# A change to a kernel

A Trainium2 kernel in raw Bass for eight cores. Each change is traced through the code before it is run; then its result is given, and at the end why.

## The inputs

From the reference program:

~~~python
D_MODEL = 1024
BATCH = 8
SEQ = 4096
DEPTH = 2
N_META = 16
BLOCK = 128
N_PAD = BLOCK - N_META
NEG_INF = -1e30
FOX_HEADS = 8
FOX_HEAD_DIM = 64
FOX_WIDTH = FOX_HEADS * FOX_HEAD_DIM
MLA_HEADS = 8
MLA_NOPE_DIM = 64
MLA_ROPE_DIM = 32
MLA_V_DIM = 64
MLA_Q_RANK = 384
MLA_KV_RANK = 256
MLA_WIDTH = MLA_HEADS * MLA_V_DIM
ROPE_THETA = 10000.0
N_EXPERTS = 16
N_GROUPS = 4
EXPERTS_PER_GROUP = N_EXPERTS // N_GROUPS
TOP_K = 2
D_EXPERT = 256
LN_EPS = 1e-5
RMS_EPS = 1e-6
ALPHA = (2 * DEPTH) ** 0.25
BETA = (8 * DEPTH) ** -0.25
OFF_FOX_Q = FOX_WIDTH
OFF_FOX_K = OFF_FOX_Q + FOX_WIDTH
OFF_FOX_V = OFF_FOX_K + FOX_WIDTH
OFF_FOX_F = OFF_FOX_V + FOX_HEADS
OFF_MLA_CQ = OFF_FOX_F + MLA_Q_RANK
OFF_MLA_CKV = OFF_MLA_CQ + MLA_KV_RANK
OFF_MLA_KR = OFF_MLA_CKV + MLA_ROPE_DIM
OFF_G_FOX = OFF_MLA_KR + D_MODEL
IN_COLS = OFF_G_FOX + D_MODEL
SPLITS = (OFF_FOX_Q, OFF_FOX_K, OFF_FOX_V, OFF_FOX_F, OFF_MLA_CQ, OFF_MLA_CKV, OFF_MLA_KR, OFF_G_FOX)
def setup_inputs(seed: int = 0) -> dict:
    key = jax.random.key(seed)
    ks = jax.random.split(key, 24)
    f32 = jnp.float32
    nrm = lambda k, shape, scale: jax.random.normal(k, shape, f32) * scale
    gain = lambda k, shape: 1.0 + 0.02 * jax.random.normal(k, shape, f32)
    return {
        "x": jax.random.normal(ks[0], (BATCH, SEQ, D_MODEL), f32),
        "meta_tokens": nrm(ks[1], (N_META, D_MODEL), 1.0),
        "ln_in_g": gain(ks[2], (D_MODEL,)),
        "ln_in_b": nrm(ks[3], (D_MODEL,), 0.02),
        "w_in": nrm(ks[4], (DEPTH, D_MODEL, IN_COLS), D_MODEL ** -0.5),
        "fox_f_bias": 2.0 + nrm(ks[5], (DEPTH, FOX_HEADS), 0.1),
        "fox_w_o": nrm(ks[6], (DEPTH, FOX_WIDTH, D_MODEL), BETA * FOX_WIDTH ** -0.5),
        "mla_q_norm": gain(ks[7], (DEPTH, MLA_Q_RANK)),
        "mla_w_uq": nrm(ks[8], (DEPTH, MLA_Q_RANK, MLA_HEADS * (MLA_NOPE_DIM + MLA_ROPE_DIM)), MLA_Q_RANK ** -0.5),
        "mla_kv_norm": gain(ks[9], (DEPTH, MLA_KV_RANK)),
        "mla_w_ukv": nrm(ks[10], (DEPTH, MLA_KV_RANK, MLA_HEADS * (MLA_NOPE_DIM + MLA_V_DIM)), MLA_KV_RANK ** -0.5),
        "mla_w_o": nrm(ks[11], (DEPTH, MLA_WIDTH, D_MODEL), BETA * MLA_WIDTH ** -0.5),
        "w_out": nrm(ks[12], (DEPTH, D_MODEL, D_MODEL), BETA * D_MODEL ** -0.5),
        "ln1_g": gain(ks[13], (DEPTH, D_MODEL)),
        "ln1_b": nrm(ks[14], (DEPTH, D_MODEL), 0.02),
        "router_w": nrm(ks[15], (D_MODEL, N_EXPERTS), D_MODEL ** -0.5),
        "router_b": nrm(ks[16], (N_EXPERTS,), 0.01),
        "w_gate": nrm(ks[17], (DEPTH, N_EXPERTS, D_MODEL, D_EXPERT), D_MODEL ** -0.5),
        "w_up": nrm(ks[18], (DEPTH, N_EXPERTS, D_MODEL, D_EXPERT), D_MODEL ** -0.5),
        "w_down": nrm(ks[19], (DEPTH, N_EXPERTS, D_EXPERT, D_MODEL), BETA * D_EXPERT ** -0.5),
        "ln2_g": gain(ks[20], (DEPTH, D_MODEL)),
        "ln2_b": nrm(ks[21], (DEPTH, D_MODEL), 0.02),
    }
~~~

## The kernel

This version passes the check below. Parts that the changes do not touch are left out, as marked.

~~~python
import numpy as np
import concourse.bass as bass
import concourse.mybir as mybir
from concourse.bass_utils import run_bass_kernel_spmd
F32 = mybir.dt.float32
BF16 = mybir.dt.bfloat16
I32 = mybir.dt.int32
AF = mybir.ActivationFunctionType
ALU = mybir.AluOpType
AX = mybir.AxisListType
D = 1024
KC = 8
SEQ = 4096
NMETA = 16
NPAD = 112
T = SEQ + 128
NT = T // 128
# ... lines 18 to 21 left out
MT = (2 * T + NE * (MS - 1)) // MS
TP = 4352
XROWS = NE * TP
WROW = 2 * KC * DE + 2 * D
CR_EOFF, CR_KD, CR_THR, CR_IOTA, CR_LT = 0, 16, 32, 49, 49 + MT
CR_N = 49 + MT + 256
IN_COLS = 4264
ALPHA = (2 * DEPTH) ** 0.25
# ... lines 30 to 35 stand in the diff
class Op:
    __slots__ = ("eng", "meth", "args", "kw", "dma", "idx", "marked", "waits", "dsem", "dval", "ticket")
    def __init__(self, eng, meth, args, kw, dma):
        self.eng, self.meth, self.args, self.kw, self.dma = eng, meth, args, kw, dma
# ... lines 40 to 43 left out
class Rec:
    ENGS = ("pe", "act", "dve", "pool", "sp")
    NQ = 12
    def __init__(self):
        self.ops = {e: [] for e in self.ENGS}
        self.state = {}
        self.seen = {e: {p: -1 for p in self.ENGS} for e in self.ENGS}
# ... lines 51 to 54 left out
    def _st(self, key):
        buf, sub = key if isinstance(key, tuple) else (key, None)
        d = self.state.setdefault(buf, {})
        return buf, sub, d
    def _deps(self, reads, writes):
        deps = []
        for key in reads:
            buf, sub, d = self._st(key)
            subs = list(d.keys()) if sub is None else [s for s in (sub, None) if s in d]
            for s in subs:
                if d[s][0] is not None:
                    deps.append(d[s][0])
        for key in writes:
            buf, sub, d = self._st(key)
            subs = list(d.keys()) if sub is None else [s for s in (sub, None) if s in d]
            for s in subs:
                if d[s][0] is not None:
                    deps.append(d[s][0])
                deps.extend(d[s][1])
        return deps
    def _update(self, op, reads, writes):
        for key in reads:
            buf, sub, d = self._st(key)
            if sub is None:
                for s in list(d.keys()):
                    d[s][1].append(op)
                d.setdefault(None, [None, []])
                if op not in d[None][1]:
                    d[None][1].append(op)
            else:
                d.setdefault(sub, [None, []])[1].append(op)
        for key in writes:
            buf, sub, d = self._st(key)
            if sub is None:
# ... lines 89 to 92 left out
    def op(self, eng, meth, *args, r=(), w=(), dma=False, final=False, **kw):
# ... lines 94 to 96 left out
        if self.pending.get(eng):
            o.waits.extend(self.pending[eng])
            self.pending[eng] = []
        for dpo in self._deps(r, w):
            if dpo is o:
                continue
            if dpo.dma:
# ... lines 104 to 107 left out
                o.waits.append(dpo)
            else:
# ... lines 110 to 115 left out
                o.waits.append(dpo)
        if dma:
# ... lines 118 to 122 left out
            if prev > 0 and self.seen_dma[eng].get(o.dsem, 0) < prev:
                self.seen_dma[eng][o.dsem] = prev
                o.waits.append(("dma", o.dsem, prev))
# ... lines 126 to 157 left out
    def replay(self, nc, sems, dsems):
# ... lines 159 to 165 left out
        with nc.Block() as block:
            for e in self.ENGS:
                ops = self.ops[e]
                last = (e == "sp")
# ... lines 170 to 191 left out
class K:
# ... lines 193 to 199 left out
    def dram_in(self, name, shape, dt=F32):
        h = self.nc.dram_tensor(name, list(shape), dt, kind="ExternalInput")
        self.inp[name] = h
        return h.ap()
    def dram_out(self, name, shape, dt=F32):
        return self.nc.dram_tensor(name, list(shape), dt, kind="ExternalOutput").ap()
    def dram(self, name, shape, dt):
        return self.nc.dram_tensor(name, list(shape), dt).ap()
    def sb(self, name, shape, dt):
        return self._at(name, shape, dt, "persist")
    def _at(self, name, shape, dt, region):
# ... lines 211 to 213 left out
        if region == "persist":
            off = self.sb_off
            self.sb_off += nbytes
            assert self.ph_off is None, "persistent alloc after phase alloc"
        else:
            if self.ph_off is None:
                self.ph_off = self.sb_off
            off = self.ph_off
# ... lines 222 to 225 left out
    def psb(self, name, shape, dt):
        return self._at(name, shape, dt, "phase")
# ... lines 228 to 232 left out
    def pe(self, meth, *a, **k):
        return self.R.op("pe", meth, *a, **k)
    def act(self, meth, *a, **k):
        return self.R.op("act", meth, *a, **k)
    def dve(self, meth, *a, **k):
        return self.R.op("dve", meth, *a, **k)
    def pool(self, meth, *a, **k):
        return self.R.op("pool", meth, *a, **k)
    def dma(self, out, in_, r=(), w=(), cast=False, final=False):
        eng = "pool" if cast else "sp"
        return self.R.op(eng, "dma_start", out=out, in_=in_, r=r, w=w, dma=True, final=final)
# ... lines 244 to 253 left out
def setup(k):
    nc = k.nc
    C = Ctx()
    k.C = C
    C.x = k.dram_in("x", [T, D])
    C.ln_in_g = k.dram_in("ln_in_g", [D]); C.ln_in_b = k.dram_in("ln_in_b", [D])
    C.w_in = k.dram_in("w_in", [DEPTH, D, IN_COLS])
    C.fox_f_bias = k.dram_in("fox_f_bias", [DEPTH, 8])
    C.fox_w_o = k.dram_in("fox_w_o", [DEPTH, 512, D])
    C.mla_q_norm = k.dram_in("mla_q_norm", [DEPTH, 384])
    C.mla_w_uq = k.dram_in("mla_w_uq", [DEPTH, 384, 768])
    C.mla_kv_norm = k.dram_in("mla_kv_norm", [DEPTH, 256])
    C.mla_w_ukv = k.dram_in("mla_w_ukv", [DEPTH, 256, 1024])
    C.mla_w_o = k.dram_in("mla_w_o", [DEPTH, 512, D])
    C.w_out = k.dram_in("w_out", [DEPTH, D, D])
    C.ln1_g = k.dram_in("ln1_g", [DEPTH, D]); C.ln1_b = k.dram_in("ln1_b", [DEPTH, D])
    C.router_w = k.dram_in("router_w", [D, NE]); C.router_b = k.dram_in("router_b", [NE])
    C.w_moe = k.dram_in("w_moe", [DEPTH, NE, 128, WROW])
# ... lines 272 to 279 stand in the diff
    C.c_pcol = k.dram_in("c_pcol", [128, 1])
    C.c_ones8 = k.dram_in("c_ones8", [8, T])
    C.c_cs = k.dram_in("c_cs", [128, T])
    C.out = k.dram_out("out", [SEQ, D])
    C.H = [k.dram("Hs%d" % i, [T, D], F32) for i in range(2)]
    C.WB = [k.dram("WB%d" % i, [NE * 128, WROW], BF16) for i in range(DEPTH)]
    C.XG = k.dram("XG", [XROWS, D], BF16)
# ... lines 287 to 294 stand in the diff
    C.identb = k.sb("identb", [128, 128], BF16)
    C.utb = k.sb("utb", [128, 128], BF16)
    C.onesb = k.sb("onesb", [128, 128], BF16)
    C.padcol = k.sb("padcol", [128, 1], F32)
    C.rowm = k.sb("rowm", [128, NT, NE], F32)
    C.gate = k.sb("gate", [128, NT, 2], F32)
    C.yidx = k.sb("yidx", [128, NT, 2], I32)
    C.xrow = k.sb("xrow", [128, NT, 2], I32)
    C.run = k.sb("run", [128, 5, NE], F32)
    C.nhalf = k.sb("nhalf", [128, 2], F32)
    k.pool("memset", C.nhalf[:], -0.5, w=["nhalf"])
    k.pool("memset", C.onesb[:], 1.0, w=["onesb"])
    k.dma(C.utb[:], C.c_ut, w=["utb"], cast=True)
    for row in (64, 65, 66):
        k.dma(C.QTf[:, row, :], C.c_ones8, w=[("QTf", "ones%d" % row)], cast=True)
    k.dma(C.KTf[:, 67, :], C.c_ones8, w=[("KTf", "ones")], cast=True)
    k.dma(C.identb[:], C.c_ident, w=["identb"], cast=True)
    k.dma(C.padcol[:], C.c_padcol, w=["padcol"])
    return C
NLN = 4
def alloc_ln(k, hb=True, n=NLN):
    C = k.C
    C.lnx = [k.psb("lnx%d" % i, [128, D], F32) for i in range(n)]
    C.hb = [k.psb("hb%d" % i, [128, D], BF16) for i in range(n)] if hb else None
    C.lst = [k.psb("lst%d" % i, [128, 12], F32) for i in range(n)]
    C.lmv = [k.psb("lmv%d" % i, [128, 8], F32) for i in range(n)]
    C.gbc = k.psb("gbc", [128, D], F32); C.bbc = k.psb("bbc", [128, D], F32)
    C.ln_pending = []
def load_ln_params(k, g1d, b1d, scale=None):
    C = k.C
# ... lines 325 to 329 left out
def ln_flush(k, keep=0):
    C = k.C
    while len(C.ln_pending) > keep:
        C.ln_pending.pop(0)()
def ln_gen(k, items, emit, scale=1.0):
    C = k.C
# ... lines 336 to 338 left out
    for part in (items[:half], items[half:]):
        for (s, i) in part:
            x, st, mv, X, ST, MV = names(s)
# ... lines 342 to 345 left out
    for (s, i) in items:
        x, st, mv, X, ST, MV = names(s)
# ... lines 348 to 350 left out
    for (s, i) in items:
        x, st, mv, X, ST, MV = names(s)
        k.dve("scalar_tensor_tensor", out=mv[:, 5:6], in0=mv[:, 0:1], scalar=-1.0, in1=mv[:, 4:5],
              op0=ALU.mult, op1=ALU.mult, r=[MV], w=[MV])
    for (s, i) in items:
        x, st, mv, X, ST, MV = names(s)
        k.act("activation", out=x[:], in_=x[:], func=AF.Identity, scale=mv[:, 4:5], bias=mv[:, 5:6], r=[X, MV], w=[X])
    yield
    for (s, i) in items:
        x, st, mv, X, ST, MV = names(s)
        k.dve("tensor_tensor", out=x[:], in0=x[:], in1=C.gbc[:], op=ALU.mult, r=[X, "gbc"], w=[X])
    yield
    for (s, i) in items:
        x, st, mv, X, ST, MV = names(s)
# ... lines 365 to 369 left out
def emit_hT(k, dst, dname):
    C = k.C
    def emit(s, i):
# ... lines 373 to 375 left out
        def deferred():
            bk = 6 + (i % 2)
            pst = C.bank[bk][:].bitcast(BF16)
            for kc in range(KC):
                k.pe("transpose", out=pst[:, kc * 128:(kc + 1) * 128], in_=hb[:, kc * 128:(kc + 1) * 128],
                     identity=C.identb[:], r=[HB, "identb"], w=[("bank", bk)])
# ... lines 382 to 385 left out
def emit_rows(k, dst, dname):
    C = k.C
    def emit(s, i):
        x, X = C.lnx[s], ("lnx", s)
        k.act("activation", out=C.hT[:, i, :, :].rearrange("p k t -> p (k t)"), in_=x[:], func=AF.Copy, scale=1.0 / ALPHA,
# ... lines 391 to 394 left out
    C = k.C
# ... lines 396 to 399 left out
    C = k.C
# ... lines 401 to 403 left out
def load_combine(k, Hin, hin_name, n):
    C = k.C
    yb = [[k.psb("yb%d_%d" % (a, b), [128, D], F32) for b in range(2)] for a in range(n)]
    cnt = [0]
    def load(s, i):
# ... lines 409 to 413 left out
        for j in range(2):
            k.dve("scalar_tensor_tensor", out=C.lnx[s][:], in0=yb[q][j][:], scalar=C.gate[:, i, j:j + 1], in1=C.lnx[s][:],
                  op0=ALU.mult, op1=ALU.add, r=[("yb", (q, j)), ("gate", i // 4), ("lnx", s)], w=[("lnx", s)])
# ... lines 417 to 426 stand in the diff
    k.new_phase()
    win = C.w_in[l].rearrange("(kc p) c -> p kc c", p=128)
    wv = k.psb("wv", [128, KC, 512], BF16)
    wcqf = k.psb("wcqf", [128, KC, 392], BF16)
# ... lines 431 to 437 stand in the diff
    junk = k.psb("junk", [128, 384], BF16)
    cqn = [k.psb("cqn%d" % i, [128, 640], BF16) for i in range(2)]
    gq = k.psb("gq", [128, 8], F32)
    z_all = k.psb("z_all", [128, NT, 8], F32)
# ... lines 442 to 445 left out
    augT = k.psb("augT", [32, T], BF16)
    stg = [k.psb("stg%d" % i, [128, 512], BF16) for i in range(3)]
    rt = [k.psb("rt%d" % i, [128, 512], F32) for i in range(2)]
    lf_all = k.psb("lf_all", [128, NT, 8], F32)
    carry = k.psb("carry", [128, NT, 8], F32)
    aug_all = k.psb("aug_all", [128, NT, 32], F32)
    hb_all = k.psb("hb_all", [128, NT, 8], BF16)
    cs = k.psb("cs", [128, T], F32)
# ... lines 454 to 460 left out
    k.dma(wv[:], win[:, :, OV:OV + 512], w=["wv"], cast=True)
    k.dma(wcqf[:], win[:, :, OF:OF + 392], w=["wcqf"], cast=True)
    k.dma(wckv[:], win[:, :, OCKV:OCKV + 256], w=["wckv"], cast=True)
    k.dma(wkr[:], win[:, :, OKR:OKR + 32], w=["wkr"], cast=True)
    k.dma(fbias[:], bcast_row(C.fox_f_bias[l], 8), w=["fbias"])
    for kc in range(3):
# ... lines 467 to 475 stand in the diff
        s_ = i % 2
        tc = slice(i * 128, (i + 1) * 128)
        b0 = 3 * s_
        for (bk, w_, wn, ncol) in ((b0, wv, "wv", 512), (b0 + 1, wcqf, "wcqf", 392), (b0 + 2, wckv, "wckv", 256)):
            for kc in range(KC):
                k.pe("matmul", C.bank[bk][:, 0:ncol], lhsT=C.hT[:, i, kc, :], rhs=w_[:, kc, :], start=(kc == 0), stop=(kc == KC - 1),
                     r=[("hT", i), wn], w=[("bank", bk)])
    def chain_tile(i):
        s_ = i % 2
        tc = slice(i * 128, (i + 1) * 128)
        b0 = 3 * s_
        bv, ba, bb = C.bank[b0], C.bank[b0 + 1], C.bank[b0 + 2]
# ... lines 488 to 494 stand in the diff
        cq = cqn[s_]; CQ = ("cqn", s_)
        k.dve("tensor_scalar", out=cq[:, 0:384], in0=ba[:, 8:392], scalar1=m[:, 6:7], scalar2=None, op0=ALU.mult, r=[M, ("bank", b0 + 1)], w=[CQ])
        k.dve("tensor_scalar", out=cq[:, 384:640], in0=bb[:, 0:256], scalar1=m[:, 7:8], scalar2=None, op0=ALU.mult, r=[M, ("bank", b0 + 2)], w=[CQ])
        pst = C.bank[6 + s_][:].bitcast(BF16)
        for j in range(5):
            k.pe("transpose", out=pst[:, j * 128:(j + 1) * 128], in_=cq[:, j * 128:(j + 1) * 128], identity=C.identb[:],
                 r=[CQ, "identb"], w=[("bank", 6 + s_)])
        k.act("activation", out=cqnT[:, :, tc], in_=pst[:, 0:384].rearrange("p (k t) -> p k t", k=3), func=AF.Copy,
              r=[("bank", 6 + s_)], w=[("cqnT", i)])
        k.act("activation", out=ckvnT[:, :, tc], in_=pst[:, 384:640].rearrange("p (k t) -> p k t", k=2), func=AF.Copy,
              r=[("bank", 6 + s_)], w=[("ckvnT", i)])
    pend_chain = []
    def stepA_push(i):
        mm_tile(i)
        if pend_chain:
            chain_tile(pend_chain.pop(0))
        pend_chain.append(i)
# ... lines 512 to 519 left out
    for i0 in range(0, NT, NLN):
        tiles = list(range(i0, min(NT, i0 + NLN)))
# ... lines 522 to 562 left out
        bk = 2 + (i0 // 4) % 2
# ... lines 564 to 579 left out
        s_ = c % 2
# ... lines 581 to 585 left out
        for gi, (g0, n) in enumerate(GROUPS):
# ... lines 587 to 598 left out
    for gi, (g0, n) in enumerate(GROUPS):
# ... lines 600 to 624 left out
    for h in range(8):
        for gi, (g0, n) in enumerate(GROUPS):
# ... lines 627 to 629 left out
            for kc in range(3):
                k.pe("matmul", C.bank[bA][0:96, 0:n], lhsT=wuq[:, kc, h * 96:(h + 1) * 96], rhs=cqnT[:, kc, g0:g0 + n], start=(kc == 0), stop=(kc == 2),
                     r=["wuq", "cqnT"], w=[("bank", bA)])
            for kc in range(3):
                k.pe("matmul", C.bank[bB][0:96, 0:n], lhsT=wuqR[:, kc, h * 96:(h + 1) * 96], rhs=cqnT[:, kc, g0:g0 + n], start=(kc == 0), stop=(kc == 2),
                     r=["wuqR", "cqnT"], w=[("bank", bB)])
            for kc in range(2):
                k.pe("matmul", C.bank[bC][0:64, 0:n], lhsT=wukv[:, kc, h * 64:(h + 1) * 64], rhs=ckvnT[:, kc, g0:g0 + n], start=(kc == 0), stop=(kc == 1),
                     r=["wukv", "ckvnT"], w=[("bank", bC)])
            k.act("activation", out=qs[0:64, 0:n], in_=C.bank[bA][0:64, 0:n], func=AF.Copy, r=[("bank", bA)], w=[QS])
            k.dve("tensor_tensor", out=rt[0][64:96, 0:n], in0=C.bank[bA][64:96, 0:n], in1=cs[64:96, g0:g0 + n], op=ALU.mult, r=[("bank", bA), "cs"], w=[("rt", 0)])
            k.dve("tensor_tensor", out=rt[1][64:96, 0:n], in0=C.bank[bB][64:96, 0:n], in1=cs[96:128, g0:g0 + n], op=ALU.mult, r=[("bank", bB), "cs"], w=[("rt", 1)])
            k.dve("tensor_tensor", out=qs[64:96, 0:n], in0=rt[0][64:96, 0:n], in1=rt[1][64:96, 0:n], op=ALU.add, r=[("rt", 0), ("rt", 1)], w=[QS])
            k.dma(C.QTm[h, :, g0:g0 + n], qs[0:96, 0:n], r=[QS], w=[("QTm", (h, gi))])
            ks = stg[cnt % 3]; KS = ("stg", cnt % 3)
            cnt += 1
            k.act("activation", out=ks[0:64, 0:n], in_=C.bank[bC][0:64, 0:n], func=AF.Copy, r=[("bank", bC)], w=[KS])
            k.dma(C.KTm[h, 0:64, g0:g0 + n], ks[0:64, 0:n], r=[KS], w=[("KTm", (h, gi, "n"))])
    for i in range(NT):
        s_ = i % 2
        tc = slice(i * 128, (i + 1) * 128)
        bk = 6 + s_
# ... lines 652 to 771 stand in the diff
    alloc_ln(k, hb=False)
    load_ln_params(k, C.ln1_g[l], C.ln1_b[l], scale=ALPHA)
    rt = Router(k)
    emit = emit_rows(k, Hout, hout_name)
    win = C.w_in[l].rearrange("(kc p) c -> p kc c", p=128)
# ... lines 777 to 784 stand in the diff
    fwo = C.fox_w_o[l].rearrange("(m p) c -> p m c", p=128)
    mwo = C.mla_w_o[l].rearrange("(m p) c -> p m c", p=128)
    for c in range(KC):
        cs_ = slice(c * 128, (c + 1) * 128)
        k.dma(wgf[:, :, cs_], win[:, :, OGF + c * 128:OGF + (c + 1) * 128], w=[("wgf", c)], cast=True)
        k.dma(wgm[:, :, cs_], win[:, :, OGM + c * 128:OGM + (c + 1) * 128], w=[("wgm", c)], cast=True)
        k.dma(wof[:, :, cs_], fwo[:, :, cs_], w=[("wof", c)], cast=True)
        k.dma(wom[:, :, cs_], mwo[:, :, cs_], w=[("wom", c)], cast=True)
# ... lines 793 to 811 stand in the diff
            cc += 1
            cs_ = slice(c * 128, (c + 1) * 128)
            for kc in range(KC):
                k.pe("matmul", C.bank[b0][:, 0:n], lhsT=wgf[:, kc, cs_], rhs=C.hT[:, g0 // 128:(g0 + n) // 128, kc, :], start=(kc == 0), stop=(kc == KC - 1),
                     r=[("wgf", c)] + hk, w=[("bank", b0)])
            for kc in range(KC):
# ... lines 818 to 828 stand in the diff
                  r=[("bank", b0 + 2), ("sg", q_)], w=[("tt", q_)])
            k.dve("tensor_tensor", out=tt[q_ + 1][:, 0:n], in0=C.bank[b0 + 3][:, 0:n], in1=sg[q_ + 1][:, 0:n], op=ALU.mult,
                  r=[("bank", b0 + 3), ("sg", q_ + 1)], w=[("tt", q_ + 1)])
            k.pool("tensor_tensor", out=mT[:, c, 0:n], in0=tt[q_][:, 0:n], in1=tt[q_ + 1][:, 0:n], op=ALU.add,
# ... lines 833 to 836 left out
            if lngen[0] is not None:
                if next(lngen[0], "done") == "done":
                    lngen[0] = None
        if lngen[0] is not None:
# ... lines 841 to 843 left out
        items = list(enumerate(tiles))
        for j in range(max(len(tiles), len(prev))):
            if j < len(tiles):
# ... lines 847 to 849 left out
                for half in range(2):
                    bk = 2 * (j % 2) + half
                    for kc in range(KC):
                        k.pe("matmul", C.bank[bk][:, 0:512], lhsT=mT[:, kc, j * 128:(j + 1) * 128], rhs=wo[:, kc, half * 512:(half + 1) * 512],
                             start=(kc == 0), stop=(kc == KC - 1), r=["mT", "wo"], w=[("bank", bk)])
# ... lines 855 to 860 stand in the diff
                rt.logits(prev[j - 1], j - 1)
        if prev:
            rt.logits(prev[-1], len(prev) - 1)
# ... lines 864 to 870 left out
    for j, i in enumerate(prev):
# ... lines 872 to 876 left out
class Router:
    def __init__(self, k):
        self.k = k
        C = k.C
# ... lines 881 to 889 left out
        self.pend = None
# ... lines 891 to 894 left out
    def transpose(self, i, j):
        k, C = self.k, self.k.C
        bk = 6 + (i % 2)
        pst = C.bank[bk][:].bitcast(BF16)
# ... lines 899 to 905 left out
        k, C = self.k, self.k.C
# ... lines 907 to 910 left out
        k, C = self.k, self.k.C
# ... lines 912 to 937 left out
        self.pend = tiles
# ... lines 939 to 941 left out
        k, C = self.k, self.k.C
# ... lines 943 to 945 left out
    def rank(self):
        if self.pend is None:
            return
        k, C = self.k, self.k.C
        tiles = self.pend
        self.pend = None
        n = len(tiles)
        N = n * NE
        i0, gi = tiles[0], tiles[0] // 4
# ... lines 955 to 985 left out
    C = k.C
# ... lines 987 to 1032 left out
def phase4(k, l):
    C = k.C
# ... lines 1035 to 1048 left out
        s_ = t % NB
        k.gather(xg[s_][:].rearrange("p two k c -> p (two k c)"), xv, xidx[:, t:t + 1], r=["xidx", "XG"], w=[("xg", s_)])
        k.gather(wt[s_][:], C.WB[l], widx[:, t:t + 1], r=["widx", "WB"], w=[("wm", s_)])
    def trans(t):
        s_ = t % NB
        for sub in range(2):
            bk = 6 + sub
            pst = C.bank[bk][:].bitcast(BF16)
# ... lines 1057 to 1065 left out
        s_ = t % NB
        q_ = t % 2
        for (bk, o) in ((0, 0), (1, KC * DE)):
# ... lines 1069 to 1076 left out
    def down(t):
        s_ = t % NB
# ... lines 1079 to 1093 left out
        k.dma(yv[t], ys[q_][:].rearrange("p two d -> p (two d)"), r=[("ys", (q_, 0)), ("ys", (q_, 1))], w=[("YG", t)])
# ... lines 1095 to 1107 left out
def final_ln(k, l, Hin, hin_name):
    C = k.C
# ... lines 1110 to 1114 left out
    for b0 in range(1, NT, 4):
        items = [(((b0 - 1) // 4 % 2) * 4 + j, b0 + j) for j in range(4)]
        for s_, i in items:
            load(s_, i)
        for _ in ln_gen(k, items, emit):
            pass
# ... lines 1121 to 1127 stand in the diff
        else:
            phase1(k, l, C.ln2_g[l - 1], C.ln2_b[l - 1], lambda kk: load_combine(kk, C.H[1], "H1", 2), C.H[0], "H0")
        attention(k, ATT, l)
# ... lines 1131 to 1143 left out
    R.replay(nc, sems, dsems)
def host_consts():
    c = {}
# ... lines 1147 to 1156 stand in the diff
    pos = (np.arange(T) - NPAD).astype(np.float32)
    ang = pos[None, :] * inv[np.arange(128) % 16][:, None]
    cs = np.cos(ang).astype(np.float32)
    sn = np.sin(ang).astype(np.float32)
    sel_sin = ((np.arange(128) // 32) % 2 == 1)[:, None]
    c["c_cs"] = np.where(sel_sin, sn, cs).astype(np.float32)
    c["c_ones8"] = np.ones((8, T), np.float32)
    row = np.zeros(CR_N, np.float32)
    row[CR_EOFF:CR_EOFF + NE] = np.arange(NE) * TP
    ii = np.arange(4)[:, None]; jj = np.arange(4)[None, :]
    row[CR_KD:CR_KD + 16] = np.where(jj > ii, 0.0, np.where(jj < ii, 1e-37, 1.0)).reshape(-1)
    row[CR_THR:CR_THR + 17] = np.arange(17) * MS
    row[CR_IOTA:CR_IOTA + MT] = np.arange(MT)
    row[CR_LT:CR_LT + 256] = (np.arange(NE)[None, :] <= np.arange(NE)[:, None]).reshape(-1)
    c["c_row"] = row
    pcol = np.arange(128, dtype=np.float32)[:, None]
    c["c_pcol"] = pcol
    return c
def make_in_maps(inputs):
    x = np.asarray(inputs["x"], np.float32)
    meta = np.asarray(inputs["meta_tokens"], np.float32)
    shared = {}
    for name in ["ln_in_g", "ln_in_b", "w_in", "fox_f_bias", "fox_w_o", "mla_q_norm", "mla_w_uq",
                 "mla_kv_norm", "mla_w_o", "w_out", "ln1_g", "ln1_b", "router_w", "router_b", "ln2_g", "ln2_b"]:
        shared[name] = np.ascontiguousarray(np.asarray(inputs[name], np.float32))
    wkv = np.asarray(inputs["mla_w_ukv"], np.float32).reshape(DEPTH, 256, 8, 2, 64)
    shared["mla_w_ukv"] = np.ascontiguousarray(
        np.concatenate([wkv[:, :, :, 0, :].reshape(DEPTH, 256, 512), wkv[:, :, :, 1, :].reshape(DEPTH, 256, 512)], axis=2))
    wm = np.empty((DEPTH, NE, 128, WROW), np.float32)
    for o, nm, kc, f in ((0, "w_gate", KC, DE), (KC * DE, "w_up", KC, DE), (2 * KC * DE, "w_down", 2, D)):
# ... lines 1187 to 1209 left out
~~~

## The check

Each version is built for the chip and then run in the instruction-level simulator with its race detector on. The run must end, and the outputs must be finite and agree with the reference within bounds. A version can fail by a data race, a semaphore race, a deadlock, NaN or inf, wrong values, a read of memory that it has not written, or a refusal by the build. The simulator fills memory that was never written with NaN and refuses most reads of bytes that still belong to an earlier tile. The race detector takes semaphore waits and drains, with what follows from them, as order. Queue order serves between TensorE's matmuls and transposes, except in the row-tile case below; on another engine it does not order a compute instruction's write after an earlier compute instruction's read, whatever the distance. It also counts as data races, when nothing orders them, two engines on one PSUM bank and 32-partition quadrant, reads included; two matmuls from different row tiles of one tiling mode into one bank and quadrant; and two Pool instructions in which different Q7 cores both read or both write the same 16 partitions, the cores being counted from each operand's start partition. A wait on an engine's compute instruction covers its earlier compute instructions. Most reads of SBUF or PSUM bytes last written under another tensor's name are refused, padding included.

## Change 1, to the kernel above

~~~diff
--- before.py
+++ after.py
@@ -30,6 +30,7 @@
 LN_EPS = 1e-5
 RMS_EPS = 1e-6
 NEG = -30000.0
+VW = 65
 GROUPS = [(g * 512, min(512, T - g * 512)) for g in range((T + 511) // 512)]
 AGROUPS = [(0, 128)] + [(128 + 512 * g, 512) for g in range(8)]
 OQ, OK_, OV, OF, OCQ, OCKV, OKR, OGF, OGM = 0, 512, 1024, 1536, 1544, 1928, 2184, 2216, 3240
@@ -272,8 +273,6 @@
     C.ln2_g = k.dram_in("ln2_g", [DEPTH, D]); C.ln2_b = k.dram_in("ln2_b", [DEPTH, D])
     C.c_ident = k.dram_in("c_ident", [128, 128])
     C.c_cmask = k.dram_in("c_cmask", [128, 128])
-    C.c_pmask = k.dram_in("c_pmask", [128, 512])
-    C.c_cmask0 = k.dram_in("c_cmask0", [128, 128])
     C.c_ut = k.dram_in("c_ut", [128, 128])
     C.c_padcol = k.dram_in("c_padcol", [128, 1])
     C.c_row = k.dram_in("c_row", [CR_N])
@@ -287,8 +286,8 @@
     C.YG = k.dram("YG", [MT * MS, D], F32)
     C.QTf = k.dram("QTf", [8, 68, T], BF16); C.KTf = k.dram("KTf", [8, 68, T], BF16)
     C.QTm = k.dram("QTm", [8, 96, T], BF16); C.KTm = k.dram("KTm", [8, 96, T], BF16)
-    C.Vf = k.dram("Vf", [8, 128, NT, 128], BF16); C.Vm = k.dram("Vm", [8, 128, NT, 128], BF16)
-    C.OTf = k.dram("OTf", [128, 4, T], BF16); C.OTm = k.dram("OTm", [128, 4, T], BF16)
+    C.Vf = k.dram("Vf", [4, 128, NT, 2 * VW], BF16); C.Vm = k.dram("Vm", [4, 128, NT, 2 * VW], BF16)
+    C.OR = k.dram("OR", [T, D], BF16)
     C.psall = k.ps("psall", [128, 8, 512], F32)
     C.bank = [C.psall[:, i, :] for i in range(8)]
     C.hT = k.sb("hT", [128, NT, KC, 128], BF16)
@@ -417,10 +416,14 @@
     return load
 def evac_v(k, src_bank_ap, vst, s, bankkey, dst_dram, i):
     C = k.C
-    sv = src_bank_ap.rearrange("p (m two d) -> p m two d", two=2, d=64)
-    k.act("activation", out=vst[:, :, 0, 0:64], in_=sv[:, :, 0, :], func=AF.Copy, r=[bankkey], w=[("vst", s)])
-    k.dve("tensor_copy", out=vst[:, :, 1, 64:128], in_=sv[:, :, 1, :], r=[bankkey], w=[("vst", s)])
-    k.dma(dst_dram[:, :, i, :].rearrange("h p d -> p h d"), vst[:].rearrange("p m two d -> p (m two) d"),
+    sv = src_bank_ap.rearrange("p (h d) -> p h d", d=64)
+    if i == 0:
+        k.dve("tensor_scalar", out=vst[:, :, 0:64], in0=sv, scalar1=C.padcol[:, 0:1], scalar2=None, op0=ALU.mult,
+              r=[bankkey, "padcol"], w=[("vst", s)])
+    else:
+        k.act("activation", out=vst[:, 0:4, 0:64], in_=sv[:, 0:4, :], func=AF.Copy, r=[bankkey], w=[("vst", s)])
+        k.dve("tensor_copy", out=vst[:, 4:8, 0:64], in_=sv[:, 4:8, :], r=[bankkey], w=[("vst", s)])
+    k.dma(dst_dram[:, :, i, :].rearrange("m p c -> p m c"), vst[:].rearrange("p (m two) d -> p m (two d)", two=2),
           r=[("vst", s)], w=[("V", i)])
 def phase1(k, l, ln_g, ln_b, make_load, Hout, hout_name):
     C = k.C
@@ -431,7 +434,7 @@
     wckv = k.psb("wckv", [128, KC, 256], BF16)
     wt = [k.psb("wt%d" % i, [128, KC, 128], BF16) for i in range(2)]
     wkr = k.psb("wkr", [128, KC, 32], BF16); wkrR = k.psb("wkrR", [128, KC, 32], BF16)
-    vst = [k.psb("vst%d" % i, [128, 4, 2, 128], BF16) for i in range(2)]
+    vst = [k.psb("vst%d" % i, [128, 8, VW], BF16) for i in range(3)]
     cqnT = k.psb("cqnT", [128, 3, T], BF16); ckvnT = k.psb("ckvnT", [128, 2, T], BF16)
     fbias = k.psb("fbias", [128, 8], F32)
     sm = [k.psb("sm%d" % i, [128, 64], F32) for i in range(2)]
@@ -467,9 +470,10 @@
         k.dma(gq[:, kc:kc + 1], C.mla_q_norm[l][kc * 128:(kc + 1) * 128].rearrange("(p o) -> p o", o=1), w=["gq"])
     for kc in range(2):
         k.dma(gq[:, 4 + kc:5 + kc], C.mla_kv_norm[l][kc * 128:(kc + 1) * 128].rearrange("(p o) -> p o", o=1), w=["gq"])
-    for s_ in range(2):
-        k.pool("memset", vst[s_][:, :, 0, 64:128], 1.0, w=[("vst", s_)])
-        k.pool("memset", vst[s_][:, :, 1, 0:64], 1.0, w=[("vst", s_)])
+    for s_ in range(3):
+        k.pool("memset", vst[s_][:], 1.0, w=[("vst", s_)])
+    k.dve("tensor_scalar", out=vst[2][:], in0=vst[2][:], scalar1=C.padcol[:, 0:1], scalar2=None, op0=ALU.mult,
+          r=["padcol", ("vst", 2)], w=[("vst", 2)])
     k.dve("tensor_scalar", out=wkrR[:, :, 0:16], in0=wkr[:, :, 16:32], scalar1=-1.0, scalar2=None, op0=ALU.mult, r=["wkr"], w=["wkrR"])
     k.dve("tensor_copy", out=wkrR[:, :, 16:32], in_=wkr[:, :, 0:16], r=["wkr"], w=["wkrR"])
     def mm_tile(i):
@@ -488,7 +492,8 @@
         m = sm[s_]; M = ("sm", s_)
         k.act("activation", out=junk[:, 0:384], in_=ba[:, 8:392], func=AF.Square, scale=384 ** -0.5, accum_out=m[:, 0:1], r=[("bank", b0 + 1)], w=[M, "junk"])
         k.act("activation", out=junk[:, 0:256], in_=bb[:, 0:256], func=AF.Square, scale=256 ** -0.5, accum_out=m[:, 1:2], r=[("bank", b0 + 2)], w=[M, "junk"])
-        evac_v(k, bv[:, 0:512], vst[s_], s_, ("bank", b0), C.Vf, i)
+        vs = s_ if i else 2
+        evac_v(k, bv[:, 0:512], vst[vs], vs, ("bank", b0), C.Vf, i)
         k.dve("tensor_tensor", out=z_all[:, i, :], in0=ba[:, 0:8], in1=fbias[:], op=ALU.add, r=[("bank", b0 + 1), "fbias"], w=[("z_all", i)])
         k.pool("tensor_scalar", out=m[:, 2:4], in0=m[:, 0:2], scalar1=1.0, scalar2=RMS_EPS, op0=ALU.mult, op1=ALU.add, r=[M], w=[M])
         k.pool("tensor_tensor", out=m[:, 6:8], in0=m[:, 2:4], in1=C.nhalf[:, 0:2], op=ALU.pow, r=[M, "nhalf"], w=[M])
@@ -652,120 +657,152 @@
         for kc in range(2):
             k.pe("matmul", C.bank[bk][:, 0:512], lhsT=ckvnT[:, kc, tc], rhs=wukv[:, kc, 512:1024], start=(kc == 0), stop=(kc == 1),
                  r=["wukv", ("ckvnT", i)], w=[("bank", bk)])
-        evac_v(k, C.bank[bk][:, 0:512], vst[s_], s_, ("bank", bk), C.Vm, i)
+        vs = s_ if i else 2
+        evac_v(k, C.bank[bk][:, 0:512], vst[vs], vs, ("bank", bk), C.Vm, i)
+def att_units(g0, n):
+    qb0 = g0 // 128
+    nq = n // 128
+    if nq == 1:
+        return [[(j, qb0, 0, 128 * j, True) for j in range(2)]]
+    us = []
+    for kb in range(qb0):
+        for j in range(2):
+            us.append([(j, kb, 0, 0, False)])
+    for j in range(2):
+        us.append([(j, qb0, 0, 0, True)])
+    for j in range(2):
+        us.append([(j, qb0 + 1, 1, 0, True), (j, qb0 + 3, 3, 384, True)])
+    us.append([(j, qb0 + 2, 2, 256 * j, True) for j in range(2)])
+    return us
 def attention(k, calls, l):
     C = k.C
     k.new_phase()
     DKM = max(c[3] for c in calls)
+    NS = 3
     qT = [k.psb("qT%d" % i, [DKM, 2, T], BF16) for i in range(2)]
     kT = [k.psb("kT%d" % i, [DKM, 2, T], BF16) for i in range(2)]
-    vv = [k.psb("vv%d" % i, [128, 2, NT, 128], BF16) for i in range(2)]
-    pb = [k.psb("pb%d" % i, [128, 2, 512], BF16) for i in range(2)]
-    rr = [k.psb("rr%d" % i, [128, 512], F32) for i in range(2)]
-    osb = [k.psb("osb%d" % i, [128, 512], F32) for i in range(2)]
-    pb.append(k.psb("pb2", [128, 2, 512], BF16))
-    ost = [k.psb("ost%d" % i, [128, 512], BF16) for i in range(6)]
+    vv = [k.psb("vv%d" % i, [128, NT, 2 * VW], BF16) for i in range(2)]
+    pb = [k.psb("pb%d" % i, [128, 3, 512], BF16) for i in range(NS)]
+    zr = [k.psb("zr%d" % i, [128, 8], F32) for i in range(3)]
+    ost = [k.psb("ost%d" % i, [128, 4, 2, 64], BF16) for i in range(3)]
     C.cmask = k.psb("cmask", [128, 128], BF16)
-    C.pmask = k.psb("pmask", [128, 512], BF16)
-    C.cmask0 = k.psb("cmask0", [128, 128], BF16)
     k.dma(C.cmask[:], C.c_cmask, w=["cmask"], cast=True)
-    k.dma(C.pmask[:], C.c_pmask, w=["pmask"], cast=True)
-    k.dma(C.cmask0[:], C.c_cmask0, w=["cmask0"], cast=True)
     if l == 0:
         zt = k.psb("zt", [128, D], BF16)
         k.dve("memset", zt[:], 0.0, w=["zt"])
-    ocnt = [0]
-    step = 0
-    pend = []
-    def drain(keep):
-        while len(pend) > keep:
-            f, post = pend.pop(0)
-            f()
-            if post is not None:
-                post()
     NHP = 4 * len(calls)
     def load_pair(hpg, part=None):
-        QT, KT, V, Dk, scale, OT, nm = calls[hpg // 4]
+        QT, KT, V, Dk, scale, co = calls[hpg // 4]
         s_ = hpg % 2
         n_ = 0
         for j in range(2):
             h = 2 * (hpg % 4) + j
             for (dst, src, rk, wk) in ((qT[s_][0:Dk, j, :], QT[h], ["QTf", "QTm"], ("qT", s_)),
-                                       (kT[s_][0:Dk, j, :], KT[h], ["KTf", "KTm"], ("kT", s_)),
-                                       (vv[s_][:, j, :, :], V[h], ["V"], ("vv", s_))):
+                                       (kT[s_][0:Dk, j, :], KT[h], ["KTf", "KTm"], ("kT", s_))):
                 if part is None or part == n_:
                     k.dma(dst, src, r=rk, w=[wk])
                 n_ += 1
+        if part is None or part == n_:
+            k.dma(vv[s_][:], V[hpg % 4], r=["V"], w=[("vv", s_)])
+    ocnt = [0]
+    def post(hpg, gi):
+        g0, n = AGROUPS[gi]
+        nq = n // 128
+        co = calls[hpg // 4][5] + (hpg % 4) * 128
+        oc = ocnt[0] % 3
+        ocnt[0] += 1
+        for j in range(2):
+            o3 = C.bank[6 + j][:, 0:nq * VW].rearrange("p (q c) -> p q c", c=VW)
+            z = zr[oc][:, 4 * j:4 * j + nq]
+            ZK = ("zr", (oc, j))
+            if gi == 0:
+                k.dve("tensor_scalar", out=z, in0=o3[:, :, 64], scalar1=1e-30, scalar2=None, op0=ALU.max, r=[("bank", 6 + j)], w=[ZK])
+                k.dve("reciprocal", out=z, in_=z, r=[ZK], w=[ZK])
+            else:
+                k.dve("reciprocal", out=z, in_=o3[:, :, 64], r=[("bank", 6 + j)], w=[ZK])
+            k.dve("tensor_tensor", out=ost[oc][:, 0:nq, j, :], in0=o3[:, :, 0:64], in1=z.unsqueeze(2).broadcast_to([128, nq, 64]), op=ALU.mult,
+                  r=[("bank", 6 + j), ZK], w=[("ost", (oc, j))])
+        k.dma(C.OR[g0:g0 + n, co:co + 128].rearrange("(q p) c -> p q c", p=128), ost[oc][:, 0:nq].rearrange("p q j d -> p q (j d)"),
+              r=[("ost", (oc, 0)), ("ost", (oc, 1))], w=[("OR", (hpg, gi))])
+    units = []
+    for hpg in range(NHP):
+        for gi, (g0, n) in enumerate(AGROUPS):
+            us = att_units(g0, n)
+            seen = set()
+            for ui, u in enumerate(us):
+                first = []
+                for (j, kb, qt, off, diag) in u:
+                    first.append(j not in seen)
+                    seen.add(j)
+                units.append((hpg, gi, u, first, ui == len(us) - 1, ui == 0))
+    steps = []
+    cur = []
+    for un in units:
+        if cur and (len(cur) == 3 or cur[0][0] // 4 != un[0] // 4 or un[1] == 0 or cur[-1][1] == 0):
+            steps.append(cur)
+            cur = []
+        cur.append(un)
+    steps.append(cur)
+    def background(hpg, gi):
+        if 2 <= gi <= 6 and hpg + 1 < NHP:
+            load_pair(hpg + 1, gi - 2)
+        if gi in (4, 8):
+            e = 2 * hpg + (gi == 8)
+            gate = [("ost", ((ocnt[0] - 1) % 3, 0))]
+            k.dma(C.WB[l][e * 128:(e + 1) * 128, :].rearrange("p (a b) -> (p a) b", b=2048),
+                  C.w_moe[l, e].rearrange("p (a b) -> (p a) b", b=2048), r=gate, w=[("WB", (l, e))], cast=True)
+            if l == 0:
+                k.dma(C.XG[e * TP:(e + 1) * TP, :].rearrange("(p a) d -> p a d", p=128),
+                      zt[:].unsqueeze(1).broadcast_to([128, TP // 128, D]), r=["zt"] + gate, w=[("XG", ("z", e))])
+    def qk(si):
+        st = steps[si]
+        base = 3 * (si % 2)
+        for b, (hpg, gi, u, first, last, newg) in enumerate(st):
+            Dk = calls[hpg // 4][3]
+            s_ = hpg % 2
+            g0, n = AGROUPS[gi]
+            bk = base + b
+            for (j, kb, qt, off, diag) in u:
+                w_ = n - qt * 128 if not (qt == 2) else 256
+                if n == 128:
+                    w_ = 128
+                k.pe("matmul", C.bank[bk][:, off:off + w_], lhsT=kT[s_][0:Dk, j, kb * 128:(kb + 1) * 128],
+                     rhs=qT[s_][0:Dk, j, g0 + qt * 128:g0 + qt * 128 + w_], start=True, stop=not diag,
+                     r=[("kT", s_), ("qT", s_)], w=[("bank", bk)])
+                if diag:
+                    k.pe("matmul", C.bank[bk][:, off:off + 128], lhsT=C.identb[:], rhs=C.cmask[:], start=False, stop=True,
+                         r=["identb", "cmask"], w=[("bank", bk)])
+    def expo(si):
+        st = steps[si]
+        base = 3 * (si % 2)
+        nb = len(st)
+        w_ = 256 if st[0][1] == 0 else 512
+        k.act("activation", out=pb[si % NS][:, 0:nb, 0:w_], in_=C.psall[:, base:base + nb, 0:w_], func=AF.Exp, scale=calls[st[0][0] // 4][4],
+              r=[("bank", base + b) for b in range(nb)], w=[("pb", si % NS)])
+    def pv(si):
+        st = steps[si]
+        for b, (hpg, gi, u, first, last, newg) in enumerate(st):
+            s_ = hpg % 2
+            g0, n = AGROUPS[gi]
+            nq = n // 128
+            qb0 = g0 // 128
+            for (j, kb, qt, off, diag), fst in zip(u, first):
+                for q in range(qt, nq):
+                    c0 = off + (q - qt) * 128
+                    k.pe("matmul", C.bank[6 + j][:, q * VW:(q + 1) * VW], lhsT=pb[si % NS][:, b, c0:c0 + 128],
+                         rhs=vv[s_][:, kb, j * VW:(j + 1) * VW], start=fst and q == qt, stop=(kb == qb0 + q),
+                         r=[("pb", si % NS), ("vv", s_)], w=[("bank", 6 + j)])
+            if last:
+                post(hpg, gi)
+                background(hpg, gi)
     load_pair(0)
-    for hpg in range(NHP):
-        QT, KT, V, Dk, scale, OT, nm = calls[hpg // 4]
-        hp = hpg % 4
-        s_ = hpg % 2
-        for gi, (g0, n) in enumerate(AGROUPS):
-            if 2 <= gi <= 7 and hpg + 1 < NHP:
-                load_pair(hpg + 1, gi - 2)
-            if gi in (4, 8):
-                e = 2 * hpg + (gi == 8)
-                k.dma(C.WB[l][e * 128:(e + 1) * 128, :].rearrange("p (a b) -> (p a) b", b=2048),
-                      C.w_moe[l, e].rearrange("p (a b) -> (p a) b", b=2048),
-                      r=[("ost", (2 * (ocnt[0] - 1)) % 6)], w=[("WB", (l, e))], cast=True)
-                if l == 0:
-                    k.dma(C.XG[e * TP:(e + 1) * TP, :].rearrange("(p a) d -> p a d", p=128),
-                          zt[:].unsqueeze(1).broadcast_to([128, TP // 128, D]),
-                          r=["zt", ("ost", (2 * (ocnt[0] - 1)) % 6)], w=[("XG", ("z", e))])
-            qb0 = g0 // 128
-            nkb = qb0 + n // 128
-            ob = 6
-            def make_pv(pkb, plo, pnn, psl, last, s_=s_):
-                def f():
-                    for j in range(2):
-                        k.pe("matmul", C.bank[ob + j][:, plo:plo + pnn], lhsT=vv[s_][:, j, pkb, :], rhs=pb[psl][:, j, 0:pnn],
-                             start=(pkb == 0), stop=last, r=[("vv", s_), ("pb", psl)], w=[("bank", ob + j)])
-                return f
-            def make_post(hp=hp, gi=gi, g0=g0, n=n, OT=OT, nm=nm):
-                def post():
-                    slots = []
-                    for j in range(2):
-                        r_ = rr[j]; RR = ("rr", j)
-                        if j == 0:
-                            po, pz = slice(0, 64), slice(64, 128)
-                        else:
-                            po, pz = slice(64, 128), slice(0, 64)
-                        k.dve("tensor_copy", out=osb[j][po, 0:n], in_=C.bank[ob + j][po, 0:n], r=[("bank", ob + j)], w=[("osb", j)])
-                        k.dve("tensor_copy", out=r_[po, 0:n], in_=C.bank[ob + j][pz, 0:n], r=[("bank", ob + j)], w=[RR])
-                        slots.append((j, r_, RR, po))
-                    oc = ocnt[0] % 3
-                    ocnt[0] += 1
-                    for (j, r_, RR, po) in slots:
-                        h = 2 * hp + j
-                        os_ = ost[2 * oc + j]; OS = ("ost", 2 * oc + j)
-                        k.dve("reciprocal", out=r_[po, 0:n], in_=r_[po, 0:n], r=[RR], w=[RR])
-                        k.dve("tensor_tensor", out=os_[po, 0:n], in0=osb[j][po, 0:n], in1=r_[po, 0:n], op=ALU.mult, r=[("osb", j), RR], w=[OS])
-                        k.dma(OT[po, hp, g0:g0 + n], os_[po, 0:n], r=[OS], w=[(nm, (h, gi))])
-                return post
-            for kb in range(nkb):
-                lo = max(0, kb * 128 - g0)
-                nn = n - lo
-                sl_ = step % 3
-                step += 1
-                diag = kb >= qb0
-                for j in range(2):
-                    bk = 2 * sl_ + j
-                    k.pe("matmul", C.bank[bk][:, 0:nn], lhsT=kT[s_][0:Dk, j, kb * 128:(kb + 1) * 128], rhs=qT[s_][0:Dk, j, g0 + lo:g0 + n],
-                         start=True, stop=not (diag or kb == 0), r=[("kT", s_), ("qT", s_)], w=[("bank", bk)])
-                    if kb == 0:
-                        k.pe("matmul", C.bank[bk][:, 0:nn], lhsT=C.identb[:], rhs=C.pmask[:, 0:nn], start=False, stop=not diag,
-                             r=["identb", "pmask"], w=[("bank", bk)])
-                    if diag:
-                        cm = C.cmask0 if kb == 0 else C.cmask
-                        k.pe("matmul", C.bank[bk][:, 0:128], lhsT=C.identb[:], rhs=cm[:], start=False, stop=True,
-                             r=["identb", "cmask", "cmask0"], w=[("bank", bk)])
-                k.act("activation", out=pb[sl_][:, :, 0:nn], in_=C.psall[:, 2 * sl_:2 * sl_ + 2, 0:nn], func=AF.Exp, scale=scale,
-                      r=[("bank", 2 * sl_), ("bank", 2 * sl_ + 1)], w=[("pb", sl_)])
-                last = (kb == nkb - 1)
-                pend.append((make_pv(kb, lo, nn, sl_, last), make_post() if last else None))
-                drain(2)
-    drain(0)
+    ns = len(steps)
+    for si in range(ns):
+        qk(si)
+        expo(si)
+        if si >= 1:
+            pv(si - 1)
+    pv(ns - 1)
 def phase3(k, l, Hin, hin_name, Hout, hout_name):
     C = k.C
     k.new_phase()
@@ -777,8 +814,8 @@
     wgf = k.psb("wgf", [128, KC, D], BF16); wgm = k.psb("wgm", [128, KC, D], BF16)
     wof = k.psb("wof", [128, 4, D], BF16); wom = k.psb("wom", [128, 4, D], BF16)
     wo = k.psb("wo", [128, KC, D], BF16)
-    otf = [k.psb("otf%d" % i, [128, 4, 512], BF16) for i in range(2)]
-    otm = [k.psb("otm%d" % i, [128, 4, 512], BF16) for i in range(2)]
+    orow = [k.psb("orow%d" % i, [128, D], BF16) for i in range(4)]
+    oT = k.psb("oT", [128, 8, 512], BF16)
     mT = k.psb("mT", [128, KC, 512], BF16)
     sg = [k.psb("sg%d" % i, [128, 512], BF16) for i in range(4)]
     tt = [k.psb("tt%d" % i, [128, 512], F32) for i in range(4)]
@@ -793,19 +830,26 @@
     k.dma(wo[:], C.w_out[l].rearrange("(kc p) c -> p kc c", p=128), w=["wo"], cast=True)
     cc = 0
     lngen = [None]
-    def load_ot(gi_):
-        g0_, n_ = GROUPS[gi_]
-        k.dma(otf[gi_ % 2][:, :, 0:n_], C.OTf[:, :, g0_:g0_ + n_], r=["OTf"], w=[("otf", gi_ % 2)])
-        k.dma(otm[gi_ % 2][:, :, 0:n_], C.OTm[:, :, g0_:g0_ + n_], r=["OTm"], w=[("otm", gi_ % 2)])
+    def load_or(i):
+        k.dma(orow[i % 4][:], C.OR[i * 128:(i + 1) * 128, :], r=["OR"], w=[("orow", i % 4)])
+    def o_trans(i):
+        pst = C.bank[4][:].bitcast(BF16)
+        for m in range(8):
+            k.pe("transpose", out=pst[:, m * 128:(m + 1) * 128], in_=orow[i % 4][:, m * 128:(m + 1) * 128], identity=C.identb[:],
+                 r=[("orow", i % 4), "identb"], w=[("bank", 4)])
+        k.act("activation", out=oT[:, :, (i % 4) * 128:(i % 4 + 1) * 128], in_=pst.rearrange("p (m t) -> p m t", m=8), func=AF.Copy,
+              r=[("bank", 4)], w=["oT"])
+        if i + 4 < NT:
+            load_or(i + 4)
+    for i in range(4):
+        load_or(i)
+    for i in range(4):
+        o_trans(i)
     prev = []
     for gi, (g0, n) in enumerate(GROUPS):
         s_ = gi % 2
         tiles = list(range(g0 // 128, (g0 + n) // 128))
         hk = [("hT", i) for i in tiles]
-        if gi == 0:
-            load_ot(0)
-        if gi + 1 < len(GROUPS):
-            load_ot(gi + 1)
         for c in range(KC):
             b0 = 4 * (cc % 2)
             q_ = 2 * (cc % 2)
@@ -818,11 +862,11 @@
                 k.pe("matmul", C.bank[b0 + 1][:, 0:n], lhsT=wgm[:, kc, cs_], rhs=C.hT[:, g0 // 128:(g0 + n) // 128, kc, :], start=(kc == 0), stop=(kc == KC - 1),
                      r=[("wgm", c)] + hk, w=[("bank", b0 + 1)])
             for m in range(4):
-                k.pe("matmul", C.bank[b0 + 2][:, 0:n], lhsT=wof[:, m, cs_], rhs=otf[s_][:, m, 0:n], start=(m == 0), stop=(m == 3),
-                     r=[("wof", c), ("otf", s_)], w=[("bank", b0 + 2)])
+                k.pe("matmul", C.bank[b0 + 2][:, 0:n], lhsT=wof[:, m, cs_], rhs=oT[:, m, 0:n], start=(m == 0), stop=(m == 3),
+                     r=[("wof", c), "oT"], w=[("bank", b0 + 2)])
             for m in range(4):
-                k.pe("matmul", C.bank[b0 + 3][:, 0:n], lhsT=wom[:, m, cs_], rhs=otm[s_][:, m, 0:n], start=(m == 0), stop=(m == 3),
-                     r=[("wom", c), ("otm", s_)], w=[("bank", b0 + 3)])
+                k.pe("matmul", C.bank[b0 + 3][:, 0:n], lhsT=wom[:, m, cs_], rhs=oT[:, 4 + m, 0:n], start=(m == 0), stop=(m == 3),
+                     r=[("wom", c), "oT"], w=[("bank", b0 + 3)])
             k.act("activation", out=sg[q_][:, 0:n], in_=C.bank[b0][:, 0:n], func=AF.Sigmoid, r=[("bank", b0)], w=[("sg", q_)])
             k.act("activation", out=sg[q_ + 1][:, 0:n], in_=C.bank[b0 + 1][:, 0:n], func=AF.Sigmoid, r=[("bank", b0 + 1)], w=[("sg", q_ + 1)])
             k.dve("tensor_tensor", out=tt[q_][:, 0:n], in0=C.bank[b0 + 2][:, 0:n], in1=sg[q_][:, 0:n], op=ALU.mult,
@@ -855,6 +899,8 @@
                     hs = slice(half * 512, (half + 1) * 512)
                     k.dve("scalar_tensor_tensor", out=C.lnx[ls][:, hs], in0=C.lnx[ls][:, hs], scalar=ALPHA, in1=C.bank[bk][:, 0:512],
                           op0=ALU.mult, op1=ALU.add, r=[("lnx", ls), ("bank", bk)], w=[("lnx", ls)])
+            if g0 // 128 + 4 + j < NT:
+                o_trans(g0 // 128 + 4 + j)
             if j < len(prev):
                 rt.transpose(prev[j], j)
             if j > 0 and j - 1 < len(prev):
@@ -1121,7 +1167,7 @@
 def build():
     k = K()
     C = setup(k)
-    ATT = [(C.QTf, C.KTf, C.Vf, 68, 1.0, C.OTf, "OTf"), (C.QTm, C.KTm, C.Vm, 96, 96 ** -0.5, C.OTm, "OTm")]
+    ATT = [(C.QTf, C.KTf, C.Vf, 68, 1.0, 0), (C.QTm, C.KTm, C.Vm, 96, 96 ** -0.5, 512)]
     for l in range(DEPTH):
         if l == 0:
             phase1(k, l, C.ln_in_g, C.ln_in_b, load_x, C.H[0], "H0")
@@ -1147,10 +1193,6 @@
     c["c_ident"] = np.eye(128, dtype=np.float32)
     kk = np.arange(128)[:, None]; qq = np.arange(128)[None, :]
     c["c_cmask"] = np.where(kk > qq, NEG, 0.0).astype(np.float32)
-    cm0 = np.where(kk > qq, NEG, 0.0).astype(np.float32)
-    cm0[NPAD, :NPAD] = 0.0
-    c["c_cmask0"] = cm0
-    c["c_pmask"] = np.where(np.broadcast_to(kk, (128, 512)) < NPAD, NEG, 0.0).astype(np.float32)
     c["c_ut"] = (kk <= qq).astype(np.float32)
     c["c_padcol"] = (np.arange(128) >= NPAD).astype(np.float32)[:, None]
     inv = (10000.0 ** (-np.arange(16, dtype=np.float32) / 16)).astype(np.float32)
~~~

### Trace

1. Hunks, in order.
- `VW = 65` added; inputs `c_pmask`, `c_cmask0` removed.
- DRAM `Vf`/`Vm` become `[4, 128, NT, 130]`; `OTf`/`OTm` become one `OR` `[T, D]`.
- `evac_v`: new layout, and a DVE-only branch for `i == 0`.
- phase1: `vst` becomes three `[128, 8, 65]` tiles; memsets, a `padcol` product on `vst[2]`, slot `vs = s_ if i else 2` at both calls.
- attention: `att_units`, steps of three units on banks 0-2 or 3-5, PV output in banks 6 and 7, new `pb`, `zr`, `ost`, `vv`.
- phase3: `orow`, `oT`, `o_trans` in bank 4.
- `ATT` tuples and host constants follow.

2. Layout of V. `vst[:].rearrange("p (m two) d -> p m (two d)", two=2)` gives [128, 4, 130], as does `dst_dram[:, :, i, :].rearrange("m p c -> p m c")`. Pair m then holds head 2m in columns 0-64 and head 2m+1 in 65-129, which is what `vv[s_][:, kb, j * VW:(j + 1) * VW]` reads. The odd start, 130 bytes, is a multiple of the bf16 size. All of `vst` is written by the memset before any DMA reads it.

3. Does dropping the pad mask leave padded keys in the sums? `vst[2]` is 1.0 times `padcol`, so its column 64 is 0 for rows below 112, and `evac_v` at `i == 0` multiplies the values by `padcol` too. Numerator and denominator both get zero. A padded query gets denominator 0, raised by `scalar1=1e-30`; its reciprocal is 1e30, and 0 times 1e30 is 0. Nothing becomes inf here provided the exponentials of padded scores are finite; the code that makes the forget terms is left out, but nothing printed makes those scores large.

4. Units. For gi=0, offsets 0 and 128 fill 256 columns, and `expo` reads 256. For gi=1, qb0=1: kb=0 gives two full units; kb=1 two full diagonal units; then 384 columns plus 128 at 384; then 256 plus 256. Each fills 512. For gi=8, qb0=29, with 58 full units before the diagonal. Steps are cut around gi=0 and between calls, so one width and one scale hold per `expo`. No unwritten column is read.

5. Does a second `start=True` in one score bank ruin the first block? In the 384+128 unit, the first product and its mask finish before the second `start=True`. The Trainium skill's PSUM page says that such a start clears bits, not data, over the bank; the finished block stays, and the second mask lands on freshly set bits. Safe.

6. PV accumulation. `start=fst and q == qt` is true only at q=0 of the first unit. The other q columns then find clear bits and overwrite. Four outputs take 260 columns of 512. The `stop` of q=3 falls at kb=qb0+3, before kb=qb0+2 is added; the PSUM page says the last flag has no observable effect on hardware, so on the chip the sum is complete when `post` runs after the last unit.

7. Slots. `qk(si)` reuses the banks of si-2 after `expo(si-2)`, by the `("bank", …)` keys. `pb[si % 3]` waits for `pv(si-3)` by its key. Loads for hpg+1 are recorded at gi=2 to 6, in parts 0 to 4, before the first `qk` of hpg+1, and into the slot that hpg-1 has finished with. `post` reads banks 6 and 7 from DVE alone, and the next group's matmul meets those readers in `_deps`.

8. Output path. `OR` columns `co = base + hp*128`, with j*64 inside, put head h at 64h. After eight transposes chunk m is heads 2m and 2m+1, matching `fwo` and, at `4 + m`, `mwo`. `o_trans` for the next group is recorded after the present group's eight c trips, and `oT` is one key, so the reads precede the rewrite. For gi=7, only tile 32 is transposed; at gi=8 the index 36 stops it.

9. Space. In attention `vv` falls from 33792 to 17160 bytes, outweighing the 3072 that `pb` gains; `vst` falls from 4096 to 3120; phase3 swaps 16384 for 16384. No growth threatens the limit.

10. Removed waits, at `evac_v`. Which order did the old pair give? ACT wrote `vst` and then DVE's `tensor_copy` wrote the same key `("vst", s)`, so `_deps` made DVE wait for ACT. That wait also covers the earlier ACT instructions, namely the two `Square` activations just above. For `i > 0` both writes remain under one key, and the order remains.

11. At `i == 0` the branch holds one instruction, a DVE `tensor_scalar` with `r=[bankkey, "padcol"]` and `w=[("vst", s)]`. Tile 0 has s_=0 and b0=0. The recorded order of chain_tile(0) is:
- ACT `Square` on `ba[:, 8:392]`, `r=[("bank", b0 + 1)]`, so bank 1.
- ACT `Square` on `bb`, bank 2.
- DVE `tensor_scalar` on bank 0.
- DVE `tensor_tensor` for `z_all`, `in0=ba[:, 0:8]`, `r=[("bank", b0 + 1), "fbias"]`, so bank 1.

Does anything order the first and the fourth? The third depends on the PE writer of bank 0, the `padcol` load, and `vst[2]`, whose writers are Pool and DVE. The fourth depends on the PE writer of bank 1 and the `fbias` DMA.

12. Could `_deps` order two reads of one bank? Its loop over `reads` takes only `d[s][0]`, the last writer; the reader list is used only in the loop over `writes`. Both instructions name bank 1 in `r` alone. A DVE wait recorded earlier can only be on an ACT instruction recorded earlier than the `Square`. The reverse order is absent as well, for the `Square` is recorded before the DVE read. The DVE `cq` read of `ba` is safe, since it reads `M`, written by Pool after both Squares; `z_all` does not read `M` and precedes it. The few left-out lines of `op` are not seen, but the printed dependence rules give no edge.

13. Does the overlap count as a conflict? Both instructions read all 128 partitions of bank 1, hence every quadrant. The columns differ, but the PSUM page says that a bank and quadrant shared by two engines collides even at different addresses, ScalarE reading beside VectorE included. The check counts reads too.

14. Does another place share the gap? For Vm at `i == 0`, the bank is 6 and DVE is its sole reader at that point. The query projection reads bank bA with ACT on rows 0-63 and DVE on rows 64-95, different quadrants. In phase3 the sigmoids and the DVE products use different banks. The gap is at tile 0 of phase1, in each layer.

15. Weighing: layout, masking and slots close. The missing ACT-to-DVE wait at tile 0 exists on every schedule, because it concerns recorded order and not timing, and it is met in phase1 before attention runs. The forecast is a data race on bank 1 between the `Square` activation and the `z_all` addition.

Verdict before the run: it fails with a data race (chance of passing: 10 in 100).

### Result

The version failed with a data race.

~~~text
PsumBankConflict: PSUM bank conflict (core 0): DVE READ(psall) and the earlier Activation READ(psall) both use PSUM bank 1, partitions 0-31, and nothing orders them: the earlier instruction is Activation instruction #13 and engine DVE is only synchronized with Activation instructions through #10.
Prior Instruction I-46209 : ACT Activation out=[dt.bfloat16@junk_27_69_set:[[384, 128], [1, 384]], dt.float32@sm0_25_67_set:[[64, 128], [1, 1]]] in=[dt.float32@psall_set+520:[[4096, 128], [1, 384]], 0, 0.05103103630798288, 0] func=ActivationFunctionType.Square  update:S[sem_act]++1
Current Instruction I-59575 : DVE TensorTensor out=[dt.float32@z_all_31_73_set:[[264, 128], [1, 8]]] in=[dt.float32@psall_set+512:[[4096, 128], [1, 8]], dt.float32@fbias_24_66_set:[[8, 128], [1, 8]]] op=AluOpType.add 
~~~

## Why change 1 failed

Another version passed the same check. Against the failing version:

~~~diff
--- before.py
+++ after.py
@@ -65,6 +65,8 @@
             for s in subs:
                 if d[s][0] is not None:
                     deps.append(d[s][0])
+                if buf == "bank":
+                    deps.extend(d[s][1])
         for key in writes:
             buf, sub, d = self._st(key)
             subs = list(d.keys()) if sub is None else [s for s in (sub, None) if s in d]
@@ -683,6 +685,8 @@
     kT = [k.psb("kT%d" % i, [DKM, 2, T], BF16) for i in range(2)]
     vv = [k.psb("vv%d" % i, [128, NT, 2 * VW], BF16) for i in range(2)]
     pb = [k.psb("pb%d" % i, [128, 3, 512], BF16) for i in range(NS)]
+    zb = k.psb("zb", [128, 128], BF16)
+    k.dve("memset", zb[:], 0.0, w=["zb"])
     zr = [k.psb("zr%d" % i, [128, 8], F32) for i in range(3)]
     ost = [k.psb("ost%d" % i, [128, 4, 2, 64], BF16) for i in range(3)]
     C.cmask = k.psb("cmask", [128, 128], BF16)
@@ -787,10 +791,13 @@
             nq = n // 128
             qb0 = g0 // 128
             for (j, kb, qt, off, diag), fst in zip(u, first):
+                if fst:
+                    k.pe("matmul", C.bank[6 + j][:, 0:nq * VW], lhsT=zb[:], rhs=vv[s_][:].rearrange("p i c -> p (i c)")[:, 0:nq * VW],
+                         start=True, stop=False, r=["zb", ("vv", s_)], w=[("bank", 6 + j)])
                 for q in range(qt, nq):
                     c0 = off + (q - qt) * 128
                     k.pe("matmul", C.bank[6 + j][:, q * VW:(q + 1) * VW], lhsT=pb[si % NS][:, b, c0:c0 + 128],
-                         rhs=vv[s_][:, kb, j * VW:(j + 1) * VW], start=fst and q == qt, stop=(kb == qb0 + q),
+                         rhs=vv[s_][:, kb, j * VW:(j + 1) * VW], start=False, stop=(kb == qb0 + (2 if nq == 4 else 0) and q == nq - 1),
                          r=[("pb", si % NS), ("vv", s_)], w=[("bank", 6 + j)])
             if last:
                 post(hpg, gi)
~~~

For tile 0, `evac_v` takes its `if i == 0:` branch, a single DVE `tensor_scalar`. Just before it ACT runs `Square` on `ba[:, 8:392]`, in bank 1. Just after it DVE adds `fbias` to `ba[:, 0:8]`, also bank 1. In `_deps` the loop over `reads` takes only `d[s][0]`, the last writer, so two reads of `("bank", 1)` get no edge. The message agrees: `psall_set+520` with 384 columns against `psall_set+512` with 8. The Square is Activation #13 and DVE is synchronized only through #10. `z_all` carries no offset, so this is tile 0.

In the passing kernel the protection came by accident. ACT wrote `vst`, then DVE's `tensor_copy` wrote the same key, and that wait covered the earlier Squares. For `i > 0` it still does.

The lines `if buf == "bank":` and `deps.extend(d[s][1])` make a bank's earlier readers dependencies of a new read, so DVE waits for the Square. That is real order, so it cures the fault.

A chip would be harmed where the two overlap. The Trainium skill's PSUM page says that a ScalarE read beside a VectorE read on one bank and quadrant raises `PSUM_COLLISION` and mostly returns wrong data, disjoint columns included (chip not run).

The trace in hindsight. The forecast was right. Steps 11 and 12 decided it: the one-instruction branch drops the `vst` edge, and `_deps` adds only the last writer for a read. The message names exactly that pair, at tile 0. Step 3 leaned on left-out forget-term code, and step 12 on left-out lines of `op`; the message settles the second and leaves the first open. The result stops before attention, so the unsettled points in steps 4 to 8, such as the `stop` of q=3 in step 6, stay not run in the failing version. The trace named no second fault.

To carry over. When a change drops one of two instructions that wrote the same buffer from ACT and DVE, list what that write-after-write wait also ordered, above all reads of one PSUM bank by both engines, if the tracker orders reads only after writers.
